# A change to a kernel

A Trainium2 kernel in Tile. Each change is traced through the code before it is run; then its result is given, and at the end why.

## The inputs

From the reference program:

~~~python
D_MODEL = 1024
BATCH = 1
SEQ = 256
DEPTH = 2
GRID_W = 64
CTX_LEN = 256
N_MIXERS = 2
N_A = (DEPTH + 1) // 2
N_B = DEPTH // 2
D_MIX = D_MODEL
CHUNK = 128
CM_GROUPS = 8
CM_GROUP_DIM = D_MIX // CM_GROUPS
SSM_GROUP = 16
SSM_GROUPS = D_MIX // SSM_GROUP
SSM_STATE = 64
PEER_HEADS = 8
PEER_KEYS = 128
PEER_EXPERTS = PEER_KEYS * PEER_KEYS
PEER_TOPK = 16
PEER_DKEY = 512
PEER_DHALF = PEER_DKEY // 2
PEER_BLOCK = 128
N_MOD = 6
EPS = 1e-6
kernel_name = "hybrid_gmlp_s5_peer_dit"
~~~

The reference program's inputs, by name, type and shape:

~~~text
x: float32 [1, 256, 1024]
c: float32 [1, 1024]
ctx: float32 [1, 256, 1024]
c_ctx: float32 [1024]
ada_w: float32 [2, 1024, 6144]
ada_b: float32 [2, 6144]
norm1_g: float32 [2, 1024]
norm2_g: float32 [2, 1024]
final_g: float32 [1024]
cm_w_in: float32 [1, 1024, 2048]
cm_ln_g: float32 [1, 1024]
cm_ln_b: float32 [1, 1024]
cm_w_s: float32 [1, 8, 128, 128]
cm_b_s: float32 [1, 8, 128]
cm_w_out: float32 [1, 1024, 1024]
ssm_w_in: float32 [1, 1024, 1024]
ssm_lam_re: float32 [1, 2, 64, 64]
ssm_lam_im: float32 [1, 2, 64, 64]
ssm_log_step: float32 [1, 2, 64]
ssm_b_re: float32 [1, 2, 64, 64, 16]
ssm_b_im: float32 [1, 2, 64, 64, 16]
ssm_c_re: float32 [1, 2, 64, 16, 64]
ssm_c_im: float32 [1, 2, 64, 16, 64]
ssm_d: float32 [1, 1024]
ssm_w_out: float32 [1, 1024, 2048]
peer_w_q: float32 [2, 1024, 4096]
peer_keys: float32 [2, 8, 2, 128, 256]
peer_u: float32 [2, 16384, 1024]
peer_v: float32 [2, 16384, 1024]
~~~

## The kernel

This version passes the check below. Parts that the changes do not touch are left out, as marked.

~~~python
import math
from contextlib import ExitStack
import concourse.bass as bass
import concourse.tile as tile
from concourse import mybir
from concourse._compat import with_exitstack
from concourse.masks import make_identity
F32 = mybir.dt.float32
F32R = mybir.dt.float32r
F16 = mybir.dt.float16
I32 = mybir.dt.int32
U32 = mybir.dt.uint32
AF = mybir.ActivationFunctionType
OP = mybir.AluOpType
AX = mybir.AxisListType
P = 128
D = 1024
KB = D // P
SEQ = 256
CTX = 256
T = SEQ + CTX
HEADS = 8
KEYS = 128
TOPK = 16
EPS = 1e-6
NEWTON = 3
NL = 1
NE = "VVVV"
RC = 0
QS = "AAAAASAA"
LOWEST = -3.0e38
GROUPS = 64
NP = 14
NQ = 32
NS = 24
NCB = 1
NT = 48
LATE = [(0, f) for f in range(40, 48)] + [(1, f) for f in range(48)]
GC = 16
NST = 64
L = 8
NDENSE = 384
AHEAD0 = 64
TAIL0 = 0
WB = 2
KEEP0 = 8
UB = 2
VB = 2
ROWS = 4
EARLY0 = 0
MID0 = 18
AHEAD1 = 68
TAIL1 = 0
M = SEQ // L
HP = (0, 1000)
MAN = 1
FP = (0, 3, 6)
OW = (1, 2)
SQ = 0
VR = (2, 4)
AR_ = (2, 4)
UR = (3, 3)
ACTB = (1, 2)
F1 = 4
PIN = 1
HA = 50
G_A = 2
G_B = 0
GEND = 0.97
I1 = 0
TB = dict(Bd=1, BTq=2, Cd=2, wk=2)
ADA0 = 2
DG = 4
GA = 2
AF_ = 0
WU = (3, 3, 3, 2, 2, 2, 1, 0, 0)
GWB = 2
ADB = 2
WPE = (1, 1)
WPB = 2
WPC = 2
FA = (2, 2, 0)
SL = 2
TF = (2, 2)
GB = 8
PB_ = 0
CB = 0
PW = (0.0, 0.1)
AW = (0.12, 0.35)
PC_ = 1
PD_ = 0
G_C = 8
G_D = 1
HB = 0
HC = 0
HD = 0
HE = 0
HF = 0
HG = 0
GR = 8
@with_exitstack
def tile_hybrid(ctx: ExitStack, tc: tile.TileContext, I, out, stop=None):
    nc = tc.nc
    cp = ctx.enter_context(tc.tile_pool(name="cp", bufs=1))
    ps = ctx.enter_context(tc.tile_pool(name="ps", bufs=1, space=bass.MemoryType.PSUM))
    dr = ctx.enter_context(tc.tile_pool(name="dr", bufs=1, space=bass.MemoryType.DRAM))
    banks = [list(range(8)), 0]
    def bank():
        b = banks[0][banks[1] % len(banks[0])]
        banks[1] += 1
        return ps.tile([P, 512], F32, name=f"bk{b}")
    def urgent(n):
        return tc.high_priority(n) if n else ExitStack()
    def use_banks(*b):
        banks[0] = list(b)
    eng = {"A": nc.scalar, "S": nc.sync, "P": nc.gpsimd, "T": nc.tensor}
    def load(dst, src):
        return nc.sync.dma_start(dst, src)
    def pool(name, bufs=1, side=None):
        return tc.tile_pool(name=name, bufs=bufs, side=side, reuse_waits="tile")
    cT = cp.tile([P, KB, 2], F32, name="cT")
    load(cT, I["cc"].rearrange("(b p) t -> p b t", p=P))
    nc.scalar.activation(cT, cT, AF.Silu)
    cs_d = dr.tile([2, D], F32, name="cs_d")
    with pool("cs") as pc_:
        cs = pc_.tile([2, D], F32, name="cs")
        nc.scalar.dma_start(cs, I["cr"])
        nc.scalar.activation(cs, cs, AF.Silu)
        nc.scalar.dma_start(cs_d, cs)
    ident = cp.tile([P, P], F32, name="ident")
    make_identity(nc, ident[:])
    ones = cp.tile([P, P], F32, name="ones")
    nc.vector.memset(ones, 1.0)
    XT = cp.tile([P, KB, T], F32, name="XT")
    ng = cp.tile([P, 4, KB], F32, name="ng")
    ab = cp.tile([P, 2, 48], F32, name="ab")
    load(ab, I["ada_b"])
    load(ng, I["norm_g"])
    def start(pl):
        load(XT[:, :, 0:SEQ], I["x"].rearrange("(b p) t -> p b t", p=P))
        for b in range(0, KB, 2):
            pos = pl.tile([P, 2, SEQ], F32, name="pos", bufs=2)
            load(pos, I["pos"][b * P:(b + 2) * P, :].rearrange("(b p) t -> p b t", p=P))
            nc.vector.tensor_add(XT[:, b:b + 2, 0:SEQ], XT[:, b:b + 2, 0:SEQ], pos)
        load(XT[:, :, SEQ:T], I["ctx"].rearrange("(b p) t -> p b t", p=P))
    mod = cp.tile([P, 2, 48, 2], F32, name="mod")
    r2 = cp.tile([P, T], F32, name="r2")
    A1 = cp.tile([P, 2, KB, 2], F32, name="A1")
    A2 = cp.tile([P, 2, KB, 2], F32, name="A2")
    def parts_of(i, f):
        return 1 if i == 1 and f >= 16 else 2
    def scale_cols(i, f, nf):
        for a, n, s in ((A1, i, 8), (A2, 2 + i, 32)):
            if s <= f < s + 8:
                b, nt = slice(f - s, f - s + nf), parts_of(i, f)
                nc.vector.tensor_scalar(a[:, i, b, 0:nt], mod[:, i, f:f + nf, 0:nt], 1.0, None, op0=OP.add)
                nc.vector.tensor_tensor(a[:, i, b, 0:nt], a[:, i, b, 0:nt],
                                        ng[:, n, b].unsqueeze(2).to_broadcast([P, nf, nt]), op=OP.mult)
    def ada_pe(pa, f):
        pm = bank()
        for q in range(2):
            w = pa.tile([P, 4, 512], F32, name="adaw")
            ends["ada", f] = load(w, I["ada_w0"][q * 512:(q + 1) * 512, f * 512:(f + 1) * 512].rearrange("(b p) f -> p b f", p=P)).ins
            for b in range(4):
                nc.tensor.matmul(pm[0:2, :], cT[:, 4 * q + b, :], w[:, b, :], start=(q + b == 0), stop=(q + b == 4))
        row = pa.tile([2, 512], F32, name="adar")
        nc.scalar.copy(row, pm[0:2, :])
        pm = bank()
        for j in range(4):
            nc.tensor.transpose(pm[:, 2 * j:2 * j + 2], row[:, j * P:(j + 1) * P], ident[0:2, 0:2])
        nc.vector.tensor_tensor(mod[:, 0, 4 * f:4 * f + 4, :],
                                pm[:, 0:8].rearrange("p (j t) -> p j t", t=2),
                                ab[:, 0, 4 * f:4 * f + 4].unsqueeze(2).to_broadcast([P, 4, 2]), op=OP.add)
        scale_cols(0, 4 * f, 4)
    def ada_silu(pa):
        cB = pa.tile([P, 2, D], F32, name="cB", bufs=1)
        for t in range(2):
            load(cB[:, t], cs_d[t:t + 1].to_broadcast([P, D]))
        return cB
    def ada_rows(pa, blocks, cB=None, e=nc.vector):
        k = "g" if e is nc.gpsimd else "v"
        if cB is None:
            cB = ada_silu(pa)
        for i, f in blocks:
            w = pa.tile([P, D], F32, name=f"adat{k}")
            r0 = f * P - (0 if i else 3 * D)
            load(w, I[f"ada_t{i}"][r0:r0 + P, :])
            nt = parts_of(i, f)
            for t in range(nt):
                if e is nc.vector:
                    scr = pa.tile([P, D], F16, name=f"adas{k}", bufs=1)
                    e.scalar_tensor_tensor(scr, w, 1.0, cB[:, t], op0=OP.mult, op1=OP.mult,
                                           accum_out=mod[:, i, f, t:t + 1])
                else:
                    scr = pa.tile([P, D], F32, name="adap", bufs=1) if t == 0 else w
                    e.tensor_tensor(scr, w, cB[:, t], op=OP.mult)
                    nc.scalar.activation(scr, scr, AF.Copy, accum_out=mod[:, i, f, t:t + 1])
            if f % 8 == 7:
                m = mod[:, i, f - 7:f + 1, 0:nt]
                nc.vector.tensor_tensor(m, m, ab[:, i, f - 7:f + 1].unsqueeze(2).to_broadcast([P, 8, nt]), op=OP.add)
                scale_cols(i, f - 7, 8)
            yield
    def drain(g):
        for _ in g:
            pass
    SH1, G1, SH2, G2 = 0, 16, 24, 40
    PARTS = ((0, 0, SEQ), (1, SEQ, T))
    def rsqrt(v, r, y):
        nc.vector.tensor_scalar(r.bitcast(I32), v.bitcast(I32), 1, None, op0=OP.logical_shift_right)
        nc.vector.tensor_scalar(r.bitcast(I32), r.bitcast(I32), -1.0, 1597463040.0, op0=OP.mult, op1=OP.add)
        for k in range(NEWTON):
            nc.vector.tensor_mul(y, r, r)
            nc.vector.scalar_tensor_tensor(y, y, -0.5, v, op0=OP.mult, op1=OP.mult)
            nc.vector.scalar_tensor_tensor(r, y, 1.5, r, op0=OP.add, op1=OP.mult)
        return r
    def norm_add(pl, pm, b, t0, t1, e=nc.gpsimd):
        n = t1 - t0
        sq = pl.tile([P, n], F32, name="sq", bufs=2) if b else pl.tile([P, n], F32, name="sqs", bufs=1)
        nc.scalar.activation(sq, XT[:, b, t0:t1], AF.Square)
        if b == 0:
            sums[:] = [sq]
        elif b < KB - NL:
            e.tensor_tensor(sums[0], sums[0], sq, op=OP.add)
        else:
            sums.append(sq)
        if b == KB - 1:
            for j in range(n // P):
                for k, q in enumerate(sums):
                    nc.tensor.matmul(pm[:, j:j + 1], q[:, j * P:(j + 1) * P], ones[:, 0:1], start=(k == 0), stop=(k == NL))
    def norm_end(pl, pm, n, r=None):
        nb = n // P
        d, v, y = (pl.tile([P, nb], F32, name=f"{k}r") for k in "dvy")
        nc.vector.tensor_scalar(d, pm[:, 0:nb], 1.0 / D, EPS, op0=OP.mult, op1=OP.add)
        rsqrt(d, v, y)
        if r is None:
            r = pl.tile([P, n], F32, name="rr")
        o = bank()
        for j in range(nb):
            ends["norm"] = nc.tensor.matmul(o[:, j * P:(j + 1) * P], v[:, j:j + 1].to_broadcast([P, P]), ident,
                                            start=True, stop=True).ins
        (nc.vector.tensor_copy if RC else nc.scalar.copy)(r, o[:, :n])
        return r
    def rstd(pl, t0, t1, e=nc.gpsimd):
        pm = bank()[:, :t1 - t0]
        for b in range(KB):
            norm_add(pl, pm, b, t0, t1, e)
        return norm_end(pl, pm, t1 - t0)
    sums = []
    def ne(k):
        return nc.gpsimd if NE[k] == "P" else nc.vector
    ends = {}
    def split(hi, lo, src):
        nc.scalar.activation(hi, src, AF.Copy)
        return nc.vector.tensor_tensor(lo, src, hi.bitcast(F32), op=OP.subtract)
    def mm3(o, pairs):
        n = len(pairs)
        for i, ((ah, al), (bh, bl)) in enumerate(pairs):
            nc.tensor.matmul(o, ah, bh, start=(i == 0), stop=False)
            nc.tensor.matmul(o, ah, bl, start=False, stop=False)
            last = nc.tensor.matmul(o, al, bh, start=False, stop=(i == n - 1))
        return last
    def modulate(pl, r, i, a, sh, parts, keep=None):
        base, end = parts[0][1], parts[-1][2]
        for b in range(KB):
            u = pl.tile([P, end - base], F32, name="mu", bufs=2)
            for c, t0, t1, hh, hl in parts:
                x = u[:, t0 - base:t1 - base]
                bias = mod[:, i, sh + b, c:c + 1]
                nc.vector.scalar_tensor_tensor(x, XT[:, b, t0:t1], a[:, i, b, c:c + 1], r[:, t0 - base:t1 - base],
                                               op0=OP.mult, op1=OP.mult)
                nc.scalar.activation(hh[:, b], x, AF.Identity, bias=bias)
                end_ = nc.vector.scalar_tensor_tensor(hl[:, b], x, bias, hh[:, b].bitcast(F32), op0=OP.add, op1=OP.subtract)
                if keep is not None:
                    keep(b, c, t0, x, bias)
        return end_.ins
    def residual(src, i, b, gate, part, view=lambda x: x):
        c, c0, c1 = part
        nc.vector.scalar_tensor_tensor(view(XT[:, b, c0:c1]), src, mod[:, i, gate + b, c:c + 1],
                                       view(XT[:, b, c0:c1]), op0=OP.mult, op1=OP.add)
    def dump(ap):
        nc.sync.dma_start(out.rearrange("(b p) t -> p b t", p=P), ap)
    def gmlp(gw, hh, hl, r, vpump, vdone, upump, mid, pump):
        n = T
        nj = n // P
        FC = 256
        nf = D // FC
        with ExitStack() as st:
            pv = st.enter_context(pool("gm"))
            def weights(src, f):
                w = gw.tile([P, KB, FC], F32, name="gww")
                with tc.issue_after(ends["ada", GA]) if GA >= 0 else ExitStack():
                    load(w, src[:, f * FC:(f + 1) * FC].rearrange("(b p) f -> p b f", p=P))
                wh = gw.tile([P, KB, FC], F32R, name="gwh")
                wl = gw.tile([P, KB, FC], F32R, name="gwl")
                for q in range(2):
                    split(wh[:, 4 * q:4 * q + 4], wl[:, 4 * q:4 * q + 4], w[:, 4 * q:4 * q + 4])
                return wh, wl
            lnc = pv.tile([P, 2, KB], F32, name="lnc")
            load(lnc, I["cm_ln"])
            bs = pv.tile([P, HEADS, P], F32, name="bs")
            load(bs.rearrange("p h k -> p (h k)"), I["cm_b_s"].rearrange("o h k -> o (h k)").to_broadcast([P, D]))
            wsT = pv.tile([P, HEADS, P], F32, name="wsT")
            load(wsT, I["cm_w_s"].rearrange("h q p -> q h p"))
            v = [pv.tile([P, nj, FC], F32, name=f"v{f}") for f in range(nf)]
            us = {}
            def u_chunk(f):
                wh, wl = weights(I["cm_w_in"], f)
                for j in range(2):
                    pm = bank()
                    js = slice(j * P, (j + 1) * P)
                    mm3(pm, [((wh[:, b, js], wl[:, b, js]), (hh[:, b], hl[:, b])) for b in range(KB)])
                    us[2 * f + j] = pu.tile([P, n], F32, name=f"uT{2 * f + j}")
                    nc.scalar.activation(us[2 * f + j], pm, AF.Gelu_apprx_tanh)
            def layernorm(j):
                st_ = pv.tile([P, nf, 6], F32, name="st", bufs=2)
                for f in range(nf):
                    nc.vector.bn_stats(st_[:, f, :], v[f][:, j])
                mv = pv.tile([P, 2], F32, name="mv", bufs=2)
                nc.vector.bn_aggr(mv, st_)
                ve = pv.tile([P, 3], F32, name="ve", bufs=2)
                nc.vector.tensor_scalar(ve[:, 0:1], mv[:, 1:2], EPS, None, op0=OP.add)
                rsqrt(ve[:, 0:1], ve[:, 1:2], ve[:, 2:3])
                for f in range(nf):
                    nc.vector.tensor_scalar(v[f][:, j], v[f][:, j], mv[:, 0:1], ve[:, 1:2], op0=OP.subtract, op1=OP.mult)
            def spatial(h):
# ... lines 326 to 329 left out
                vs = pg.tile([P, nj, P], F32, name="vs", bufs=2)
# ... lines 331 to 335 left out
                if h % 2 == 0:
                    his.append((pv if h else pg).tile([P, 2, n], F32R, name=f"uTh{h}", tag=f"v{h // 2 - 1}" if h else "vx"))
                hi, lo = his[-1][:, h % 2], pu.tile([P, n], F32R, name=f"uTl{h}", tag=f"uT{h - 1}" if h else "ux")
# ... lines 339 to 372 left out
            pn = ps.tile([P, 512], F32, name="bk7")
# ... lines 374 to 388 left out
    i128 = cp.tile([P, KEYS], F32, name="i128")
    nc.gpsimd.iota(i128, pattern=[[1, KEYS]], base=0, channel_multiplier=0,
                   allow_small_or_imprecise_dtypes=True)
    i16 = cp.tile([P, TOPK], F16, name="i16")
    nc.vector.tensor_copy(i16, i128[:, 0:TOPK])
    def places(pg):
        iot = pg.tile([P, KEYS, 2], F16, name="iot", bufs=1)
        nc.vector.tensor_copy(iot, i128.unsqueeze(2).to_broadcast([P, KEYS, 2]))
        return iot
    def top16(pool, vals, idx, src, scr):
        nc.vector.max(vals[:, 0:8], src)
        nc.vector.max_index(idx[:, 0:8], vals[:, 0:8], src)
        nc.vector.match_replace(scr, in_to_replace=vals[:, 0:8], in_values=src, imm_value=LOWEST)
        nc.vector.max(vals[:, 8:16], scr)
        nc.vector.max_index(idx[:, 8:16], vals[:, 8:16], scr)
    def route(pr, S, gates, ids, kk, big={}):
        HH = HEADS // 2
        full = [P, HH, TOPK, TOPK]
        m3 = [P, HEADS, TOPK]
        tv = pr.tile(m3, F32, name="tv")
        for g in range(2):
            sv = pr.tile([P, HH, 2, TOPK], F32, name="sv")
            si = pr.tile([P, HH, 2, TOPK], U32, name="si")
            for h in range(HH):
                for k in range(2):
                    scr = pr.tile([P, KEYS], F32, name="scr")
                    top16(pr, sv[:, h, k, :], si[:, h, k, :], S[:, HH * g + h, k, :], scr)
                yield 2.5
            sf = pr.tile([P, 2, HH, TOPK], F16, name="sf")
            nc.vector.tensor_copy(sf.rearrange("p k h t -> p h k t"), si)
            cand = pr.tile([P, HH, TOPK, TOPK], F32, name="cand", **big)
            nc.vector.tensor_tensor(cand, sv[:, :, 0, :].unsqueeze(3).to_broadcast(full),
                                    sv[:, :, 1, :].unsqueeze(2).to_broadcast(full), op=OP.add)
            ti = pr.tile([P, HH, TOPK], U32, name="ti")
            for h in range(HH):
                scr = pr.tile([P, TOPK * TOPK], F32, name="scr2")
                top16(pr, tv[:, HH * g + h, :], ti[:, h, :], cand[:, h].rearrange("p a b -> p (a b)"), scr)
                yield 2.5
            pi = pr.tile([P, 2, HH * TOPK], U32, name="pi")
# ... lines 428 to 430 left out
            pf = pr.tile([P, 2 * HH * TOPK], F16, name="pf")
            nc.vector.tensor_copy(pf, pi.rearrange("p k n -> p (k n)"))
            oh = pr.tile([P, 2 * HH * TOPK, TOPK], F16, name="oh", **big)
# ... lines 434 to 444 left out
        te = pr.tile(m3, F32, name="te")
        nc.vector.tensor_tensor(te, tv, tv[:, :, 0:1].to_broadcast(m3), op=OP.subtract)
        nc.scalar.activation(te, te, AF.Exp)
        sm = pr.tile([P, HEADS], F32, name="sm")
# ... lines 449 to 451 left out
    wp_d = [[dr.tile([P, KB, 512], F32, name=f"wp{i}_{q}") for q in range(4)] for i in range(2)]
    def wprime_units(pw, i, nb, e):
        def parts(hk):
            h, k = hk // 2, hk % 2
            kT = pw.tile([P, 2, KEYS], F32, name="kT", bufs=nb)
            load(kT, I["peer_keys"][i, h, k].rearrange("(b p) m -> p b m", p=P))
            ws = []
            for b in range(2):
                w = pw.tile([P, D], F32, name="wqT", bufs=2 * nb)
                r0 = h * 512 + k * 256 + b * P
                load(w, I["peer_w_q"][i, r0:r0 + P, :])
                ws.append(w)
            return kT, ws
        n = 2 * HEADS
        x = [parts(0)]
        for hk in range(n):
# ... lines 468 to 470 left out
            W = pw.tile([P, KB, KEYS], F32, name="wpo", bufs=nb)
# ... lines 472 to 480 left out
    def score_weights(i, pw):
        for q in range(HEADS):
            w = pw.tile([P, KB, 256], F32, name="wpi")
            load(w, wp_d[i][q // 2][:, :, (q % 2) * 256:(q % 2 + 1) * 256])
            wh = pw.tile([P, KB, 256], F32R, name="wph")
            wl = pw.tile([P, KB, 256], F32R, name="wpl")
            for b in range(0, KB, 4):
                split(wh[:, b:b + 4], wl[:, b:b + 4], w[:, b:b + 4])
            yield wh, wl
    def scores(weights, ahead, pieces, S, done=lambda q: None):
        for q in range(HEADS):
            wh, wl = ahead.pop(0)
            ahead += [w for w in [next(weights, None)] if w]
            for (hh, hl), s in zip(pieces, S):
                pm = bank()
                mm3(pm[:, :256], [((hh[:, b], hl[:, b]), (wh[:, b], wl[:, b])) for b in range(KB)])
                nc.scalar.copy(s[:, q].rearrange("p k m -> p (k m)"), pm[:, :256])
            done(q)
    def add_back(i, acc, a0, m, p0=0):
        c = int(a0 >= SEQ)
        for q in range(2):
            pm = bank()
            for b in range(4):
                nc.tensor.transpose(pm[:, b * P:b * P + m], acc[p0:p0 + m, (4 * q + b) * P:(4 * q + b + 1) * P],
                                    ident[p0:p0 + m, p0:p0 + m])
            for b in range(4):
                residual(pm[:, b * P:b * P + m], i, 4 * q + b, G2, (c, a0, a0 + m))
    def gather_units(pg, i, hn, gates, ids, nh, finish, step=2):
        acc = pg.tile([P, D], F32, name="acc")
        dots = pg.tile([P, HEADS, TOPK], F32, name="dots")
        wts = pg.tile([P, HEADS, TOPK], F32, name="wts")
        def rows(table, h, k):
            r = pg.tile([P, D], F32, name="row", bufs=ROWS)
            tc.keep_in_program_order(nc.gpsimd.indirect_dma_start(
                out=r[:], out_offset=None, in_=I[f"peer_{table}{i}"],
                in_offset=bass.IndirectOffsetOnAxis(ap=ids[:, h, k:k + 1], axis=0)))
            return r
        for h in range(nh + 1):
            if h < nh:
                for k in range(TOPK):
                    r = rows("u", h, k)
                    scr = pg.tile([P, D], F16, name="gscr")
# ... lines 523 to 540 left out
    GT = 16
    ND = (NDENSE, SEQ)
    gd = [dr.tile([ND[i] // GT, P, KEYS, GT], F32, name=f"gd{i}") for i in range(2)]
    GSCALE = 32768.0
    def gate_units(pg, iot, i, gates, kk, nt, g0):
        R = 4
# ... lines 547 to 549 left out
        kt = pg.tile([P, P // GR, 2, GR], F16, name="kt16", bufs=1)
        nc.scalar.copy(kt.rearrange("p v q n -> p q v n"), pm[:, 0:2 * P].rearrange("p (q v n) -> p q v n", q=2, n=GR))
        gt = pg.tile([P, 2, P], F16, name="gt16", bufs=1)
        gs = pg.tile([P, P], F32, name="gs", bufs=1)
# ... lines 554 to 559 left out
        def products(u, o1, eq):
            if u % (GT // R) == 0:
                Gs[0] = pg.tile([P, KEYS, GT], F32, name="Gs")
# ... lines 563 to 575 left out
        for v in range(nt // GR):
            ns = slice(v * GR, (v + 1) * GR)
            eq = pg.tile([P, GR, KEYS, 2], F16, name="eq", bufs=3 - i)
# ... lines 579 to 581 left out
            o1 = pg.tile([P, 2] + sh[1:], F16, name="o1", bufs=3 - i)
# ... lines 583 to 592 left out
    act_d = dr.tile([KEYS, P, NDENSE], F32, name="act_d")
    def dense(pd, back_pool, i, n, hh, hl, ahead, keep, abanks, vbanks, during, between, pump,
# ... lines 595 to 598 left out
        def gate_rows(blk, g0, g1):
            if blk not in gts:
                gts[blk] = pb.tile([P, ng, kg, GT], F32, name="Gr")
            load(gts[blk][:, g0:g1].rearrange("p g k n -> p g (k n)"),
                 gd[i][g0:g1, :, blk * kg:(blk + 1) * kg, :].rearrange("g p k n -> p g (k n)"))
        def front(k1, spill=False):
            u = pd.tile([P, KB, KEYS], F32, name="ur", bufs=UR[i])
            load(u, I[f"peer_ut{i}"][k1])
            uh = pd.tile([P, KB, KEYS], F32R, name="uh", bufs=UB)
            ul = pd.tile([P, KB, KEYS], F32R, name="ul", bufs=UB)
# ... lines 609 to 611 left out
            pm = ps.tile([P, 512], F32, name=f"bk{abanks[k1 % len(abanks)]}")
            mm3(pm[:, :n], pairs)
            act = pd.tile([P, n], F32, name="act", bufs=keep + ACTB[i])
# ... lines 615 to 619 left out
        def back(k1):
            blk, j = divmod(k1, kg)
            v = pb.tile([P, D], F32, name="vr", bufs=VR[i])
# ... lines 623 to 625 left out
            else:
                act = pb.tile([P, n], F32, name="actr", bufs=AR_[i])
# ... lines 628 to 633 left out
            w = pb.tile([P, n], F32, name="w", bufs=WB)
# ... lines 635 to 637 left out
            wh = pb.tile([P, n], F32R, name="wh", bufs=WB + 1)
            wl = pb.tile([P, n], F32R, name="wl", bufs=WB + 1)
            ends["w"] = split(wh, wl, w).ins
            first, last = k1 == 0, k1 == KEYS - 1
            vh = pb.tile([P, D], F32R, name="vh", bufs=VB)
            vl = pb.tile([P, D], F32R, name="vl", bufs=VB)
# ... lines 644 to 662 left out
        vacc = [[ps.tile([P, 512], F32, name=f"bk{vbanks[2 * j + q]}") for q in range(2)] for j in range(nb)]
# ... lines 664 to 676 left out
        for j in range(nb):
            m = min(n - j * P, P)
            acc = pb.tile([P, D], F32, name="vr", bufs=VR[i])
# ... lines 680 to 683 left out
    def cmul(pool, orr, oi, ar, ai, br, bi, shape):
        t1 = pool.tile([P] + shape, F32, name=f"cm1_{shape[0]}")
        t2 = pool.tile([P] + shape, F32, name=f"cm2_{shape[0]}")
        nc.vector.tensor_tensor(t1, ar, br, op=OP.mult)
        nc.vector.tensor_tensor(t2, ai, bi, op=OP.mult)
        t3 = pool.tile([P] + shape, F32, name=f"cm3_{shape[0]}")
        t4 = pool.tile([P] + shape, F32, name=f"cm4_{shape[0]}")
        nc.vector.tensor_tensor(t3, ar, bi, op=OP.mult)
        nc.vector.tensor_tensor(t4, ai, br, op=OP.mult)
        nc.vector.tensor_sub(orr, t1, t2)
        nc.vector.tensor_add(oi, t3, t4)
    G = GROUPS
    bt_d = dr.tile([P, 2, G, P], F32, name="bt_d")
    cd_d = dr.tile([P, 2, G, L, GC], F32, name="cd_d")
    w_d = dr.tile([KB, GC, 15, 8, GC], F32, name="w_d")
    NC_ = M + CTX // L
    ph_d = dr.tile([P, 2, G, NC_], F32, name="ph_d")
    rot = cp.tile([P, 2, G], F32, name="rot")
    rho = cp.tile([P, G], F32, name="rho")
    def s5_setup(pp, sm):
        lam = sm.tile([P, 2, G], F32, name="lam")
        load(lam, I["lam"].rearrange("r p g -> p r g"))
        stp = sm.tile([P, G], F32, name="stp")
# ... lines 707 to 709 left out
        AR = sm.tile([P, L + 1, G], F32, name="AR")
        AI = sm.tile([P, L + 1, G], F32, name="AI")
        mag = sm.tile([P, G], F32, name="mag")
        nc.vector.tensor_mul(mag, lam[:, 0], stp)
        nc.scalar.activation(mag, mag, AF.Exp)
        th = sm.tile([P, G], F32, name="th")
        nc.vector.tensor_mul(th, lam[:, 1], stp)
        MAGIC = 12582912.0
        nr = sm.tile([P, G], F32, name="nr")
# ... lines 719 to 725 left out
        PI = 3.1415925
        nc.vector.tensor_scalar(th, th, PI, -PI, op0=OP.min, op1=OP.max)
        sn = sm.tile([P, G], F32, name="sn")
# ... lines 729 to 731 left out
        cs = sm.tile([P, G], F32, name="cs")
# ... lines 733 to 742 left out
        den = sm.tile([P, G], F32, name="den")
        t1 = sm.tile([P, G], F32, name="dt1")
# ... lines 745 to 748 left out
        am1 = sm.tile([P, G], F32, name="am1")
        nc.vector.tensor_scalar(am1, AR[:, 1], -1.0, None, op0=OP.add)
        cf = sm.tile([P, 2, G], F32, name="cf")
# ... lines 752 to 759 left out
        YB = pp.tile([P, 3, G, L], F32, name="YB")
        YC = pp.tile([P, 3, G, L], F32, name="YC")
        pb = sm.tile([P, 2, G, L], F32, name="pb")
# ... lines 763 to 769 left out
        t = sm.tile(sh, F32, name="pbt")
# ... lines 771 to 773 left out
        t = sm.tile(sh, F32, name="pbt")
# ... lines 775 to 778 left out
        bdgs = [pp.tile([P, 2, 4, 48], F32, name=f"bdg{k}") for k in range(3)]
# ... lines 780 to 782 left out
    def phase_units(pw):
        d = pw.tile([GC, G], F32, name="skip", bufs=1)
        load(d, I["ssm_d"])
        w = pw.tile([GC, G, GC], F32, name="skw", tag="adatv")
        mid = w_d[:, :, 7].rearrange("b c g e -> c b (g e)")
        load(w.rearrange("c (b g) e -> c b (g e)", b=KB), mid)
        dg = pw.tile([GC, G, GC], F32, name="skd", tag="adatv")
# ... lines 790 to 793 left out
        t = pw.tile([P, 3, G], F32, name="rt", bufs=1)
# ... lines 795 to 802 left out
        for g0 in range(0, G, n):
            ph = pw.tile([P, 2, n, NC_], F32, name="ph", tag="cB", bufs=1)
# ... lines 805 to 808 left out
            while k < NC_ - 1:
# ... lines 810 to 813 left out
                t = pw.tile([P, 2, n, NC_ // 2], F32, name="pht", tag="adatv")[:, :, :, :m]
# ... lines 815 to 822 left out
    def s5_units(pw, YB, YC, bdgs):
        N = 8
        def times(o, src, Y, y0, sh, x, y):
            t = pw.tile([P, 2, N, L * GC], F32, name="tp", bufs=1)
            for z in range(2):
                for r in range(2):
                    d = o[r] if z == 0 else x(t[:, r], True)
                    nc.vector.tensor_tensor(d, x(src[:, z], False).to_broadcast(sh),
                                            Y[:, (y0, 1 - y0)[z] + r].unsqueeze(y).to_broadcast(sh), op=OP.mult)
            return t
        for q in range(GROUPS // N):
            gs = slice(q * N, (q + 1) * N)
            b8 = pw.tile([P, 2, N, GC], F32, name="b8")
            load(b8, I["s5_b"][:, :, gs].rearrange("r p g c -> p r g c"))
            c8 = pw.tile([P, 2, N, GC], F32, name="c8")
            load(c8, I["s5_c"][:, :, gs].rearrange("r p g c -> p r g c"))
            Bd = pw.tile([P, 2, N, GC, L], F32, name="Bd", bufs=TB["Bd"])
# ... lines 840 to 843 left out
            for half in range(2):
                BTq = pw.tile([P, 2, 4, P], F32, name="BTq", bufs=TB["BTq"])
# ... lines 846 to 853 left out
            Cd = pw.tile([P, 2, N, L + 1, GC], F32, name="Cd", bufs=TB["Cd"])
# ... lines 855 to 861 left out
            for half in range(2):
# ... lines 863 to 866 left out
                wk = pw.tile([48, L + 1, 4, GC], F32, name="wk", bufs=TB["wk"])
# ... lines 868 to 879 left out
    def s5(r2, fill):
        uy_d = dr.tile([KB, 8, GC, L, NC_], F32, name="u_d")
        C0 = CTX // L
        order = ExitStack()
        with pool("s5m") as pm_, ExitStack() as ys:
            U8 = pm_.tile([P, G, NC_], F32, name="U8")
            BTs = [pm_.tile([P, 2, 8, P], F32, name=f"BT{k}") for k in range(2)]
            load(BTs[0], bt_d[:, :, 0:8])
            st = {}
            def load_states(b):
                if b < KB:
                    gs = slice(b * 8, (b + 1) * 8)
                    if b:
                        for r in range(2):
                            load(BTs[b % 2][:, r], bt_d[:, r, gs])
                    turn_ = pm_.tile([P, 2, 8, NC_], F32, name="turn", bufs=2)
                    load(turn_, ph_d[:, :, gs])
                    st[b] = BTs[b % 2], turn_
            def rows(b):
                load(U8[:, b * 8:(b + 1) * 8, :], uy_d[b].rearrange("g c s m -> (c s) g m"))
            with pool("s5h") as ph, pool("s5x", 2) as px:
                hh = ph.tile([P, KB, T], F32R, name="hT5h")
                hl = ph.tile([P, KB, T], F32R, name="hT5l")
                ws, sp = {}, {}
                def weight(b):
                    if b < KB:
                        ws[b] = px.tile([P, KB, P], F32, name="s5w")
                        load(ws[b], I["ssm_w_in"][:, b * P:(b + 1) * P].rearrange("(b p) f -> p b f", p=P))
                def parts(b):
                    if b < KB:
                        w = ws.pop(b)
                        wh = px.tile([P, KB, P], F32R, name="s5wh")
                        wl = px.tile([P, KB, P], F32R, name="s5wl")
                        split(wh, wl, w)
                        sp[b] = wh, wl
# ... lines 915 to 924 left out
                for b in range(KB):
# ... lines 926 to 930 left out
                    uT = px.tile([P, L, NC_], F32, name="uT5")
# ... lines 932 to 945 left out
            yh = py.tile([P, KB, SEQ], F32R, name="yh")
            yl = py.tile([P, KB, SEQ], F32R, name="yl")
            with pool("s5r", 2) as pr:
                decays = [pr.tile([P, 8, NC_], F32, name=f"dec{k}", bufs=1) for k in range(2)]
# ... lines 950 to 952 left out
                def load_readout(b):
                    if 0 <= b < KB:
                        gs = slice(b * 8, (b + 1) * 8)
                        Tm = pr.tile([P, L, 8, GC], F32, name="Tm")
                        w = w_d[b]
                        n = 8 * GC
                        load(Tm.rearrange("p j g c -> p (j g c)"),
                             bass.AP(tensor=w.tensor, offset=w.offset, ap=[[15 * n, GC], [n, L], [1, L * n]]))
                        Cr = [pr.tile([P, 8, P], F32, name="Cr", bufs=4) for r in range(2)]
                        for r in range(2):
                            load(Cr[r], cd_d[:, r, gs].rearrange("p g s c -> p g (s c)"))
                        ro[b] = Tm, Cr
                def states(b):
                    gs = slice(b * 8, (b + 1) * 8)
                    BT, turn_ = st.pop(b)
                    E = pr.tile([P, 2, 8, NC_], F32, name="E5")
# ... lines 969 to 979 left out
                    t = pr.tile([P, 2, 8, NC_], F32, name="E5t")
# ... lines 981 to 984 left out
                    W = pr.tile([P, 2, 8, NC_], F32, name="E5t")
# ... lines 986 to 989 left out
                    W = W[:, :, :, mm]
                    cs, sn = (turn_[:, r:r + 1, :, mm].to_broadcast([P, 2, 8, M]) for r in range(2))
                    t = pr.tile([P, 2, 8, M], F32, name="W5t", bufs=1)
# ... lines 993 to 995 left out
                    H = pr.tile([P, 2, 8, M], F32, name="H5")
# ... lines 997 to 1000 left out
                def readout(b, H):
                    Tm, Cr = ro.pop(b)
                    O = pr.tile([M, L, 8, GC], F32, name="O5")
# ... lines 1004 to 1014 left out
                def finish(b, O):
                    pm = bank()
                    for s in range(L):
                        nc.tensor.transpose(pm[:, s * M:(s + 1) * M], O[:, s].rearrange("p g c -> p (g c)"), ident[:M, :M])
                    y = pr.tile([P, SEQ], F32, name="yT")
                    nc.scalar.activation(y, pm[:, 0:SEQ], AF.Gelu_apprx_tanh)
                    ends["s5"] = split(yh[:, b], yl[:, b], y).ins
# ... lines 1022 to 1035 left out
            with pool("s5o", 3) as po:
                pn = ps.tile([P, 512], F32, name="bk7")
                ws.clear()
                def out_weights(k):
                    if k < 2 * KB:
                        w = po.tile([P, KB, P], F32, name="wo")
                        c0 = (k // 2) * P + (k % 2) * D
                        load(w, I["ssm_w_out"][:, c0:c0 + P].rearrange("(b p) f -> p b f", p=P))
                        wh = po.tile([P, KB, P], F32R, name="woh")
                        wl = po.tile([P, KB, P], F32R, name="wol")
                        split(wh, wl, w)
                        ws[k] = wh, wl
                out_weights(0)
                out_weights(1)
                for k in range(2 * KB):
# ... lines 1051 to 1063 left out
                    sg = po.tile([P, SEQ], F32, name="sg")
# ... lines 1065 to 1071 left out
    def routes(pl, c):
        gates = pl.tile([P, HEADS, TOPK], F32, name=f"gates{c}")
        kk = [pl.tile([P, HEADS, TOPK], F32, name=f"k{h}{c}") for h in range(2)]
        return gates, kk
    def run(*gens):
        gens = list(gens)
        while gens:
            for g in list(gens):
                try:
                    cost = next(g)
                except StopIteration:
                    gens.remove(g)
                    continue
                yield cost
    def chain(*gens):
        for g in gens:
            yield from g
    def spread(*items):
        state = [[g, n, a, b, 0] for g, n, a, b in items]
        def pump(t):
            for s in state:
                g, n, a, b, _ = s
                while s[4] < n * min((t - a) / (b - a), 1.0):
                    s[4] += next(g, None) or 1
        return pump
    def layer0():
# ... lines 1098 to 1100 left out
        hh1 = p1.tile([P, KB, T], F32R, name="hh1")
        hl1 = p1.tile([P, KB, T], F32R, name="hl1")
# ... lines 1103 to 1111 left out
            def go(k):
                for _ in range(k):
                    next(tables, None)
# ... lines 1115 to 1132 left out
        def vdone(st):
            drain(tables)
            tail.close()
            units.append(wprime_units(st.enter_context(pool("wp0", 2)), 0, WPB, (nc.vector.tensor_copy, nc.scalar.copy)[WPE[0]]))
            pa = st.enter_context(pool("adb0", ADB))
            ada.append(ada_rows(pa, [(0, f) for f in range(24, 40)] + LATE[:NP], ada_silu(pa)))
# ... lines 1139 to 1146 left out
        with pool("hx") as ph, pool("hold", side="right") as pk, ExitStack() as hold:
            hh = ph.tile([P, KB, n], F32R, name="hxh")
            hl = ph.tile([P, KB, n], F32R, name="hxl")
            gk = [routes(ph, j) for j in range(4)]
            hn = pk.tile([P, D], F32, name="hn")
            ids = pk.tile([P, HEADS, TOPK], I32, name="ids")
# ... lines 1153 to 1155 left out
            S = [pS.tile([P, HEADS, 2, KEYS], F32, name=f"S{j}") for j in range(3)]
            pr = scr.enter_context(pool("rt0", side="right"))
            s3 = ExitStack()
            S.append(s3.enter_context(pool("S3", side="right")).tile([P, HEADS, 2, KEYS], F32, name="S3"))
            with pool("hc") as pc:
                ch = pc.tile([P, KB, P], F32R, name="hch")
                cl = pc.tile([P, KB, P], F32R, name="hcl")
# ... lines 1163 to 1165 left out
                with pool("n2", side="right") as pn:
                    pmn = [None]
                    def keep(b, c, t0, x, bias):
                        if t0 != n:
                            return
                        u = pn.tile([P, P], F32, name="ku", bufs=2)
                        nc.scalar.activation(u, x, AF.Identity, bias=bias)
                        if b % 4 == 0:
                            pmn[0] = bank()
                        nc.tensor.transpose(pmn[0][:, (b % 4) * P:(b % 4 + 1) * P], u, ident)
                        if b % 4 == 3:
                            nc.scalar.copy(hn[:, (b - 3) * P:(b + 1) * P], pmn[0])
# ... lines 1178 to 1184 left out
                def done(q):
                    if q in (4, 6):
                        for _ in range(3):
                            next(rt[3])
                    for _ in range(2 + q):
                        next(more, None)
# ... lines 1191 to 1200 left out
            with pool("de0", 2) as pd, ExitStack() as rs:
# ... lines 1202 to 1204 left out
                def during(k):
                    first((k + 1) / (AHEAD0 - TAIL0 - TF[0]))
                def between():
                    drain(work)
                    scr.close()
                    pa = rs.enter_context(pool("ada1", 2, side="right"))
                    cB = ada_silu(pa) if CB else None
                    phases = phase_units(pa)
                    ada = ada_rows(pa, LATE[NS:NQ], cB)
                    cut = (AHEAD0 - KEEP0) / (2 * KEYS - AHEAD0)
                    rest.append(spread((gathers, MID0, 0.0, cut), (gathers, 128 - early - MID0, cut, GEND), (phases, 29, *PW),
                                       (ada, NQ - NS, *AW)))
                    use_banks(1)
                    rs.callback(lambda: [drain(gathers), drain(ada), drain(phases)])
                def back_work(t):
                    with tc.issue_after(ends["w"]) if PB_ <= t < PC_ else ExitStack():
                        rest[0](t)
# ... lines 1222 to 1225 left out
    def layer1():
# ... lines 1227 to 1231 left out
        def fill(w, a):
            for _ in range(w):
                next(units, None)
            for _ in range(a):
                next(ada, None)
# ... lines 1237 to 1244 left out
        with pool("hx1") as ph:
            hh = ph.tile([P, KB, n], F32R, name="hxh")
            hl = ph.tile([P, KB, n], F32R, name="hxl")
# ... lines 1248 to 1250 left out
            S = [pS.tile([P, HEADS, 2, KEYS], F32, name=f"S{j}") for j in range(2)]
# ... lines 1252 to 1265 left out
            with pool("de1", 2) as pd, ExitStack() as rs:
                rest, fin = [], {}
                units = spread((work, 160, 0, 1))
                def during(k):
                    units((k + 1) / (AHEAD1 - TAIL1 - TF[1]))
                def between():
                    drain(work)
                    scr.close()
                    pa = rs.enter_context(pool("adb2", 2, side="right"))
                    rest.append(spread((chain(ada_rows(pa, LATE[NT:]), last_rows()), len(LATE) - NT + 6, 0.1, 0.9)))
                    pf = rs.enter_context(pool("fin", side="right"))
                    fin["x"] = pf.tile([P, 2, D], F32, name="xtok")
                    fin["g"] = pf.tile([P, 2, D], F32, name="grow")
                    load(fin["g"][:, 1], I["final_g"].to_broadcast([P, D]))
                def last_rows():
                    for k in range(4):
                        pm = ps.tile([P, 512], F32, name=f"bk{2 + k % 2}")
# ... lines 1283 to 1287 left out
                    for k in range(2):
                        pm = ps.tile([P, 512], F32, name=f"bk{2 + k}")
# ... lines 1290 to 1294 left out
                def finish(vacc):
                    pf = rs.enter_context(pool("fin2", side="right"))
                    x, g = fin["x"], fin["g"]
                    ss = pf.tile([P, 2, 2], F32, name="ss")
                    d, v, y = (pf.tile([P, 2], F32, name=f"{k}f") for k in "dvy")
                    for q in range(2):
                        cs = slice(q * 512, (q + 1) * 512)
                        for j in range(2):
                            t = pf.tile([P, 512], F32, name="tf", bufs=2)
# ... lines 1304 to 1312 left out
                def back_work1(t):
                    with tc.issue_after(ends["w"]) if PD_ else ExitStack():
                        rest[0](t)
# ... lines 1316 to 1322 left out
def _pos_embed():
    import numpy as np
    half = D // 2
    omega = (1.0 / (np.float32(10000.0) ** (np.arange(half // 2, dtype=np.float32) / np.float32(half // 2)))).astype(np.float32)
    def one(pos):
        a = pos[:, None] * omega[None, :]
        return np.concatenate([np.sin(a), np.cos(a)], axis=-1)
    r = np.repeat(np.arange(SEQ // 64, dtype=np.float32), 64)
    c = np.tile(np.arange(64, dtype=np.float32), SEQ // 64)
    return np.concatenate([one(r), one(c)], axis=-1).astype(np.float32)
# ... lines 1333 to 1359 left out
def kernel(**inputs):
# ... lines 1361 to 1367 left out
    I = {n: nc.dram_tensor(n, a.shape, _mybir.dt.from_np(a.dtype), kind="ExternalInput").ap()
         for n, a in arrays.items()}
    out = nc.dram_tensor("out", (SEQ, D), F32, kind="ExternalOutput").ap()
# ... lines 1371 to 1375 left out
~~~

## The check

Each version is built for the chip and then run in the instruction-level simulator with its race detector on. The run must end, and the outputs must be finite and agree with the reference within bounds. A version can fail by a data race, a semaphore race, a deadlock, NaN or inf, wrong values, a read of memory that it has not written, or a refusal by the build. The simulator fills memory that was never written with NaN and refuses most reads of bytes that still belong to an earlier tile. Tile gives a tile its slot at its first write; tiles of one tag take their slots in the order in which the code first writes them, while other ready work may be reordered; a deadlock over slots is found when the kernel is built. The race detector takes semaphore waits and drains, with what follows from them, as order. Queue order serves between TensorE's matmuls and transposes, except in the row-tile case below; on another engine it does not order a compute instruction's write after an earlier compute instruction's read, whatever the distance. It also counts as data races, when nothing orders them, two engines on one PSUM bank and 32-partition quadrant, reads included; two matmuls from different row tiles of one tiling mode into one bank and quadrant; and two Pool instructions in which different Q7 cores both read or both write the same 16 partitions, the cores being counted from each operand's start partition. A wait on an engine's compute instruction covers its earlier compute instructions. Most reads of SBUF or PSUM bytes last written under another tensor's name are refused, padding included.

## Change 1, to the kernel above

~~~diff
--- before.py
+++ after.py
@@ -85,8 +85,8 @@
 GB = 8
 PB_ = 0
 CB = 0
-PW = (0.0, 0.1)
-AW = (0.12, 0.35)
+PW = (0.05, 0.6)
+AW = (0.1, 0.85)
 PC_ = 1
 PD_ = 0
 G_C = 8
~~~

### Trace

1. The diff has one hunk with two constants. `PW` goes from (0.0, 0.1) to (0.05, 0.6): it paces `phases` in layer 0's `between`, 29 units. `AW` goes from (0.12, 0.35) to (0.1, 0.85): it paces `ada`, NQ - NS = 8 blocks. Both generators draw on pool "ada1" (bufs 2): tags "cB" (bufs=1), "adatv" (2), "adasv" (1), "rt" and "skip". No shape or index changes; the order in which tiles are first written does.

2. Pump arithmetic. `spread` advances an item while `s[4] < n * min((t - a) / (b - a), 1.0)`. Before the change, phases reach 29 at t = 0.1 and ada starts only beyond 0.12, so all phase work precedes all ada work in program order. After it, at t just above 0.1 phases stand at 29 * 0.05/0.55 = 2.6, so 3 units, and ada takes its first. At 0.194, where ada takes its second, phases need 7.6, so 8. At 0.35 phases need 15.8, so 16, and ada 2.7, so 3. At 0.6 phases end at 29 and ada stands at 6. Blocks 7 and 8 follow by 0.85.

3. Which tiles does ada create? `CB = 0`, so `cB = ada_silu(pa) if CB else None` passes None, and the first `next` runs `cB = ada_silu(pa)`: `pa.tile([P, 2, D], F32, name="cB", bufs=1)`, 8192 bytes per partition, filled by two loads from `cs_d`. It is read by every block. The blocks are LATE[24:32], that is (1,16) to (1,23), each with nt = 1 and one `scalar_tensor_tensor` reading `w` and `cB[:, 0]`. The last read of this single cB tile is in block (1,23).

4. Which tiles does phases create? `ph = pw.tile([P, 2, n, NC_], F32, name="ph", tag="cB", bufs=1)` once per `g0`, and `pht` under tag "adatv" inside `while k < NC_ - 1`. The line that sets `n` is left out. NC_ = 32 + 32 = 64, so ph takes 512n bytes and pht 256n. Both equal their tag partners (8192 and 4096) at n = 16. That gives four groups, and 29 = 1 + 4 * 7 fits; this reading is an inference. The loop header `range(0, G, n)` and the pump total agree with several groups.

5. Is it only a wait if cB is requested while a ph is live? For the group in progress, perhaps: its remaining accesses do not need cB, and other ready work may be reordered past the blocked cB load. That ph could finish, release the slot, and let cB be written. This point alone does not prove a deadlock.

6. Then the next group's ph. Its first write needs the single "cB" slot, which is free only after cB's last reader, block (1,23). That block first needs its own `w` under "adatv", written by `load(w, I[f"ada_t{i}"]...)`. Tiles of one tag are first written in code order, and by step 2 the pht tiles of the later groups precede the w of (1,22) and (1,23) in the code. Those pht tiles belong to the phase doubling of ph, so they need that ph written.

7. The circle is: later ph waits for cB's release; cB's release waits for (1,23); w of (1,23) waits behind later pht in "adatv"; that pht waits for the later ph. No semaphore or extra ready work breaks it, as only one "cB" slot exists. The two "adatv" slots do not help, since order within the tag is fixed. Only finer details rest on left-out lines.

8. Could the callback or the pump rescue it? `rs.callback(lambda: [drain(gathers), drain(ada), drain(phases)])` only runs what is left at the end; it does not move cB's last use ahead of the phase groups already issued. At the coarse end, ada finishes at 0.85 and phases at 0.6, so the overlap is certain.

9. Remaining places. `ph_d` is still completely issued before the drain at the exit of `rs`, and the mod columns of (1,16) to (1,23) are completed with the `f % 8 == 7` addition inside the same generator. Neither loses its writer. The pool's bytes are unchanged, since tags and bufs are the same. No new operand or engine appears.

10. Ranking. The only fault found is the slot cycle across "cB" and "adatv", certain once a phase group starts after cB is written and before the last ada block. It is met while slots are scheduled, so the build should report a deadlock before any value is computed. The remaining doubt is the hidden body of `phase_units`.

Verdict before the run: it deadlocks (chance of passing: 4 in 100).

### Result

The version deadlocked.

~~~text
DeadlockException: Deadlock detected!
Tile ph_9955 (needed by I-9956, InstMemset from kernel.py::805) is waiting for a slot of tag 'cB' of pool 'ada1' (bufs=1); all of that tag's slots are held by cB_9220.
Tile Tm_17561 (needed by I-17562, InstDMACopy from kernel.py::118) is waiting for a slot of tag 'Tm' (without tag= or offset=, a tile's tag is its name) of pool 's5r' (bufs=2); all of that tag's slots are held by Tm_17321, Tm_17441.
Tile Cr_17563 (needed by I-17565, InstDMACopy from kernel.py::118) is waiting for a slot of tag 'Cr' (without tag= or offset=, a tile's tag is its name) of pool 's5r' (bufs=4); all of that tag's slots are held by Cr_17323, Cr_17324, Cr_17443, Cr_17444.
Tile kT_17649 (needed by I-17650, InstDMACopy from kernel.py::118) is waiting for a slot of tag 'kT' (without tag= or offset=, a tile's tag is its name) of pool 'wp1' (bufs=2); all of that tag's slots are held by kT_17409, kT_17529.
Tile wqT_17651 (needed by I-17652, InstDMACopy from kernel.py::118) is waiting for a slot of tag 'wqT' (without tag= or offset=, a tile's tag is its name) of pool 'wp1' (bufs=4); all of that tag's slots are held by wqT_17411, wqT_17413, wqT_17531, wqT_17533.
Tile E5_17447 (needed by I-17457, InstTensorCopy from kernel.py::974) is waiting for a slot of tag 'E5' (without tag= or offset=, a tile's tag is its name) of pool 's5r' (bufs=2); all of that tag's slots are held by E5_17220, E5_17327.
If the tiles on a line above must be live at the same time, raise bufs= for their tag or give some of them another tag.
  line 1371, in kernel: with _tile.TileContext(nc, schedule_with_timeline_sim=True) as tc:
~~~

## Trying a fix

Steps 6 and 7 found this fault: `ph_9955`, first written by the memset at line 805, waits for tag 'cB' of pool 'ada1' (bufs=1), held by `cB_9220`. The 's5r' and 'wp1' lines likely follow from it. Overlap needs separate slots; `cB` needs only one part for these blocks.

~~~diff
--- before.py
+++ after.py
@@ -173,7 +173,7 @@
                                 ab[:, 0, 4 * f:4 * f + 4].unsqueeze(2).to_broadcast([P, 4, 2]), op=OP.add)
         scale_cols(0, 4 * f, 4)
-    def ada_silu(pa):
-        cB = pa.tile([P, 2, D], F32, name="cB", bufs=1)
-        for t in range(2):
+    def ada_silu(pa, parts=2):
+        cB = pa.tile([P, parts, D], F32, name="cB", bufs=1)
+        for t in range(parts):
             load(cB[:, t], cs_d[t:t + 1].to_broadcast([P, D]))
         return cB
@@ -181,5 +181,5 @@
         k = "g" if e is nc.gpsimd else "v"
         if cB is None:
-            cB = ada_silu(pa)
+            cB = ada_silu(pa, max([parts_of(i, f) for i, f in blocks], default=1))
         for i, f in blocks:
             w = pa.tile([P, D], F32, name=f"adat{k}")
@@ -802,5 +802,5 @@
         n = 16
         for g0 in range(0, G, n):
-            ph = pw.tile([P, 2, n, NC_], F32, name="ph", tag="cB", bufs=1)
+            ph = pw.tile([P, 2, n, NC_], F32, name="ph", bufs=1)
             nc.gpsimd.memset(ph[:, 0, :, 0:1], 1.0)
             nc.gpsimd.memset(ph[:, 1, :, 0:1], 0.0)
~~~

With its own slot, `ph` waits only for the previous `ph`, and both users of "adatv" can finish in code order, so the circle opens. Both pacing constants stay. Blocks (1,16) to (1,23) read only part 0, so `cB` shrinks to 4096 bytes. If `n` is 16, "ada1" grows by 4096 bytes per partition; the main risk is that SBUF has no room for that beside the dense pools. A hidden use of "adatv" across a yield is a smaller risk. Chance of passing: 72 in 100.

The patched version passed the check.

The pass confirms that separate slots for `ph` and `cB` open the circle, and that "ada1" has room for them; the patched version was not run on a chip. It cures the fault: `PW`, `AW` and the overlap stay, at the price of 4096 more bytes per partition: the patch's context prints `n = 16`, so `ph` takes 8192 bytes and `cB` 4096 where both shared 8192. The separate slot was not run with `cB` at its full size, so shrinking `cB` is not proven necessary. No other printed place needs mending.

## Why change 1 failed

The deciding rule is in the check's text: tiles of one tag are first written in the order in which the code writes them. With one slot, the next tile of a tag waits for the last reader of the tile before it; where that reader must in turn wait for work on the next tile, neither can go on. Before the change, `PW = (0.0, 0.1)` and `AW = (0.12, 0.35)` protected these lines: all 29 phase units were pumped before `ada` began, so the last `ph` came before `cB`.

On a chip. The build stops while the instructions are being ordered, so no program exists and nothing reaches a chip.

The trace in hindsight. The trace's verdict was right. Steps 2, 6 and 7 decided it: the interleaving, then the later `ph` behind the live `cB`; the message confirms that pair. Step 2's counts (3, 8, 16 units; 8 blocks) hold on recounting. Step 8 is false in "ada finishes at 0.85": the eighth block is drawn once 8 * (t - 0.1)/0.75 exceeds 7, just past t = 0.756, and the last phase unit, at one per draw, just past t = 0.581, not 0.6; the overlap remains.

Step 4's n = 16 and four groups were marked as inference, since the kernel as printed leaves out the line setting `n`; the patch's context prints `n = 16`, which with `G = GROUPS` of 64 gives four groups. The `pht` leg in steps 6 and 7 rests partly on the left-out body of `phase_units`. The message does not name it, but the patched version passes with "adatv" still shared, so that sharing alone does not close a circle.

To carry over. When a change alters the pacing of two generators that share a one-slot tag in Tile, work out the pump windows and check that the long-lived tile is not first written between the other generator's tiles while its last reader is traced after them and must wait for work on them. If nothing holds that reader back, the later tile only waits.
